# A change to a kernel

A Trainium2 kernel in raw Bass. Each change is traced through the code before it is run; then its result is given, and at the end why.

## The inputs

From the reference program:

~~~python
D_MODEL = 1024
BATCH = 1
SEQ = 256
DEPTH = 2
D_POOL = D_MODEL // 2
POOL_WINDOWS = (2, 4, 8, 16)
N_POOL_GROUPS = len(POOL_WINDOWS)
POOL_GROUP = D_POOL // N_POOL_GROUPS
D_ATTN = D_MODEL // 2
HEAD_DIM = 64
N_HEADS = D_ATTN // HEAD_DIM
DILATED_PATTERNS = ((128, 1), (512, 4), (2048, 16))
Q_BLOCK = 128
D_IN = D_POOL + 3 * D_ATTN
D_FF = 2816
N_EXPERTS = 8
TOP_K = 2
D_FF_EXPERT = 3584
EPS = 1e-6
N_DENSE = (DEPTH + 1) // 2
N_MOE = DEPTH // 2
D_MIX = D_MODEL
N_HEADS_A = 4
N_HEADS_B = 4
N_HEADS_C = D_MIX // HEAD_DIM - N_HEADS_A - N_HEADS_B
ROPE_DIM = HEAD_DIM // 4
ROPE_THETA = 500000.0
MOBA_BLOCK = 256
MOBA_TOPK = 3
DSA_TOPK = 256
IDX_HEADS = 8
IDX_DIM = 64
N_MOD = 9
RMS_EPS = 1e-6
NEG = -1e30
D_IN_2 = sum(SPLIT_SIZES)
_drawn_inputs = setup_inputs
def setup_inputs(seed=0):
    out = dict(first_inputs(seed))
    for name, value in second_inputs(seed + 1).items():
        if name != "x":
            out[name + "_2"] = value
    return out
def setup_inputs(seed=0):
    import zlib
    import numpy as np
    out = dict(_drawn_inputs(seed))
    spreads = {}
    factors = {'b_ada_2': 2.671, 'norm_g_2': 2.771, 'qk_g_2': 8.0, 'out_g_2': 4.263}
    for name, (base, spread) in spreads.items():
        noise = np.random.default_rng([zlib.crc32(name.encode()), seed]).standard_normal(out[name].shape)
        drawn = base * np.exp(spread * noise) if base else spread * noise
        out[name] = __import__('jax').numpy.asarray(drawn.astype(out[name].dtype))
    for name, factor in factors.items():
        out[name] = (out[name] * factor).astype(out[name].dtype)
    return out
~~~

## The kernel

This version passes the check below. Parts that the changes do not touch are left out, as marked.

~~~python
from contextlib import ExitStack
import concourse.bass as bass
import numpy as np
from concourse import mybir
P = 128
T = 256
D = 1024
KB = D // P
TT = T // P
D_FF = 2816
D_FFX = 3584
NE = 8
IDX = 8
NS = 4
TILE = 3072
FB = TILE // KB // P
COLS = FB * P
HD = 64
# ... lines 19 to 26 left out
IN1_F, IN1_V = 4, (384, 128)
IN2_F, IN2_V = 7, (384, 384, 264)
IN1 = IN1_F + len(IN1_V)
IN2 = IN2_F + len(IN2_V)
IN_TILES = ([("f", i) for i in range(IN1_F)] + [("v", i) for i in range(len(IN1_V))],
# ... lines 32 to 36 left out
OUTP = -(-KB // FB)
FF = D_FF // P
FX = D_FFX // P
ADA_PER = 2 * MODB // 4
# ... lines 41 to 50 left out
HEAD_AT = {n: i for i, n in enumerate(HEADS)}
SECOND_AT = {n: i for i, n in enumerate(n for n in HEADS if HEADS[n] in FFN_STAGE)}
CAT_ORDER = (0, 1, 2, 3, 4, 5, 6, 7), (4, 5, 6, 7, 0, 1, 2, 3)
CAT_FIRST = 4, 6
# ... lines 55 to 76 left out
def build(nc, x_in, wstream, astream, crow, wpool, wrouter, vectors, consts, out):
# ... lines 78 to 83 left out
    with ctx:
# ... lines 85 to 94 left out
        a_hi = sb("a_hi", [P, KB, T], fp32r)
        a_lo = sb("a_lo", [P, KB, T], fp32r)
        sq = sb("sq", [P, KB, T])
# ... lines 98 to 101 left out
        vtok = sb("vtok", [P, TT, 1032])
        sm = sb("sm", [P, 4, T])
        st_l = [sq[:, 4 * i:4 * i + 3, :].rearrange("p k t -> p (k t)")[:, j * (T + P):(j + 1) * (T + P)]
                for i in range(2) for j in range(2)]
        sm2 = (sm, sq[:, 4:8, :])
# ... lines 107 to 111 left out
        select = (sb("select0", [P, P]), sq[:, 3, :])
# ... lines 113 to 121 left out
        place = sq[:, :, :].rearrange("p e (t c) -> p e t c", t=TT)
        ada_w = proj[:, 0:ADA_SLOTS * D // T, :].rearrange("p k t -> p (k t)").rearrange(
            "p (s n) -> p s n", s=ADA_SLOTS)
        silu_row = vtok[:, 0, 0:D]
        htok = vtok[:, :, 0:D]
# ... lines 127 to 129 left out
        wd_hi, wd_lo = (a.rearrange("p (b d) t -> p b (d t)", b=2) for a in (a_hi, a_lo))
# ... lines 131 to 136 left out
        both = sb("both", [P, 3 * KB + 1])
# ... lines 138 to 141 left out
        wp = proj[:, 16:20, :].rearrange("p (g h) (i f) -> p (g h i) f", g=4, i=2)
# ... lines 143 to 149 left out
        ps = ctx.enter_context(nc.psum_tensor("ps", [P, 8, 512], fp32))
# ... lines 151 to 164 left out
        consts_loaded = sem("consts_loaded")
# ... lines 166 to 187 left out
        in_ready = sem("in_ready")
        in_copied = sem("in_copied")
        d_ready = sem("d_ready")
        z_ready = sem("z_ready")
# ... lines 192 to 272 left out
            instruction.then_inc(chain[name], 1)
            engine.wait_ge(chain[name], counts[name])
        def chunks_before(f):
            return f * FF - (FF if f > 1 else 0)
        def moe_tile(n):
            return (STARTS[MOE_STAGE] + n) % NS, 16 * ((STARTS[MOE_STAGE] + n) // NS + 1)
        GATHER, SCATTER, TURN = (8, 11), (3, 6), (14, 17, 20, 23)
        UP = 2 * KB * P
        def ffn_loop(n):
            lead = 2 + (n - 3) % NS
            return lead, (n - 1 - lead) // NS
        def in_units(m):
            f, v = (IN1_F * FB, len(IN1_V) * TT) if m < 2 else (IN2_F * FB, len(IN2_V) * TT)
            return f, v
        UNITS_BEFORE = [0]
        for m in range(4):
            UNITS_BEFORE.append(UNITS_BEFORE[-1] + sum(in_units(m)))
        def up_part(c):
            return 2 * c - 1 if c else 0
        def down_part(c, n):
            return 2 * n - 1 if c == n - 1 else 2 * c + 2
        UNITS = []
        for tiles in IN_TILES:
            units = []
            for i, (kind, j) in enumerate(tiles):
# ... lines 298 to 303 stand in the diff
        not_last = {}
        n_ready = 0
        for m in range(4):
            for u in range(sum(in_units(m))):
                n_ready += not unit_tile(m, u)[1]
                not_last[m, u] = n_ready
        def wait_unit(engine, m, u):
            i, last = unit_tile(m, u)
            if last:
                engine.wait_ge(split_used, i + 1)
            else:
                engine.wait_ge(in_ready, not_last[m, u])
        def stick_bank(n):
            return (0, 1, 6, 7)[n % 4]
        def index_bank(i):
            return 4 + (i % 2 if i < 8 else i % 4)
        def head_part(n, half):
            if HEADS[n] in FFN_STAGE:
                return slice(half * D, (half + 1) * D)
            cut = UP if n else TILE // 2
            return slice(half * cut, cut + half * (TILE - cut))
        def norm_at(n):
            return n - (n > 4)
        def head_half(n, k):
            if HEADS[n] not in FFN_STAGE and n:
# ... lines 329 to 332 left out
        for stage in Y_STAGE:
            if stage == MOE_STAGE:
                continue
            for k in range(KB):
                last = k == KB - 1 or (stage not in FFN_STAGE and k % FB == FB - 1)
                done += not last
                Y_COUNT[stage, k] = (last, SPLITS[stage + 1] if stage in FFN_STAGE
                                     else SPLITS[stage] + k // FB + 1) if last else (last, done)
        block = ctx.enter_context(nc.Block())
        @block.sync
        def _(sp):
# ... lines 344 to 349 left out
            for dst, src in ((cst[:, :], consts), (wp[:, :, :], wpool), (wr[:, :, :], wrouter)):
                sp.dma_start(dst, src).then_inc(consts_loaded, 16)
# ... lines 352 to 367 left out
        def _(pool):
# ... lines 369 to 375 left out
            def norm(n):
                for i in range(3):
                    pool.wait_ge(sq_ready, KB * norm_at(n) + 2 * i + 2)
                    nc.gpsimd.tensor_tensor(sq[:, 2 * i, :], sq[:, 2 * i, :], sq[:, 2 * i + 1, :], ALU.add)\
# ... lines 380 to 393 left out
            def windows(m):
                pool.wait_ge(in_copied, UNITS_BEFORE[m] + 4)
                if m == 0:
                    pool.wait_ge(consts_loaded, 16 * 3)
                src = upad
                for i, step in enumerate((1, 2, 4, 8)):
                    dst = win[i % 2]
                    after(pool, "pool", nc.gpsimd.tensor_tensor(
                        dst[:, i:4, 16:16 + T], src[:, i:4, 16:16 + T],
                        src[:, i:4, 16 - step:16 - step + T], ALU.add))
                    after(pool, "pool", nc.gpsimd.tensor_scalar(
                        sq[:, i, 16:T], dst[:, i, 32:16 + T], 0.5 / step, None, ALU.mult))
                    after(pool, "pool", nc.gpsimd.tensor_tensor(
                        sq[:, i, 0:16], dst[:, i, 16:32], C("invcnt")[:, i * 16:(i + 1) * 16], ALU.mult))
                    src = dst
                nc.gpsimd.tensor_tensor(sq[:, 0:4, :], sq[:, 0:4, :], upad[:, :, 16:16 + T],
                                        ALU.subtract).then_inc(d_ready, 1)
            def ropes(m):
                n = len(PAIRS) * (m - 2)
                for i, (b, w) in enumerate(PAIRS):
# ... lines 414 to 460 left out
        def _(act):
            act.wait_ge(x_loaded, 16 * 2)
            act.wait_ge(const_set, 4)
            def head(n, half, unused=True):
# ... lines 465 to 469 left out
                nc.scalar.activation(w_hi[:, q % 2, at], ring[:, STARTS[stage] % NS, at], ACT.Copy)\
                    .then_inc(head_hi, 1)
            def norm(n):
# ... lines 473 to 478 left out
                for k in range(KB):
                    if n:
                        act.wait_ge(x_ready, KB * (n - 1 - (n == 5)) + k + 1)
                    nc.scalar.activation(sq[:, k, :], xT[:, k, :], ACT.Square,
                                         scale=both[:, KB + k:KB + k + 1] if n == 5 else D ** -0.5)\
# ... lines 484 to 503 left out
                elif n >= 5:
                    for k in range(KB):
# ... lines 506 to 510 left out
                        nc.scalar.activation(a_hi[:, k, :], sq[:, k, :], ACT.Identity, bias=shift)\
# ... lines 512 to 522 left out
                    nc.scalar.activation(hT[:, k, :], xT[:, k, :], ACT.Square).then_inc(final_sq, 1)
            def second(n, half):
                stage, at = HEADS[n], slice(half * D, (half + 1) * D)
                r, q = (STARTS[stage] + 1) % NS, (SPLITS[stage] + 1) % 2
                act.wait_ge(split_used, SPLITS[stage])
                act.wait_ge(tile_in[r], 16 * ((STARTS[stage] + 1) // NS + 1))
                return nc.scalar.activation(w_hi[:, q, at], ring[:, r, at], ACT.Copy)
            def split_input(name, src, ready, before):
                for k in range(KB):
                    act.wait_ge(ready, before + k + 1)
                    nc.scalar.activation(a_hi[:, k, :], src[:, k, :], ACT.Copy).then_inc(ah_ready, 1)
            def hi(stage, i, a, b):
                act.wait_ge(tile_in[(STARTS[stage] + i) % NS], 16 * ((STARTS[stage] + i) // NS + 1))
                q = SPLITS[stage] + i
                nc.scalar.activation(w_hi[:, q % 2, a:b], ring[:, (STARTS[stage] + i) % NS, a:b], ACT.Copy)\
                    .then_inc(hi_ready, 1)
            def hi_tile(stage, i):
                if i < STREAM[stage]:
                    for h in range(2):
                        hi_half(stage, i, h)
            def hi_half(stage, i, h):
                q = SPLITS[stage] + i
                if q >= 2:
                    act.wait_ge(split_used, q - 1)
                hi(stage, i, h * TILE // 2, (h + 1) * TILE // 2)
# ... lines 548 to 564 stand in the diff
                            dst, scale = upad[:, at, 16:16 + T], 1.0
# ... lines 566 to 572 stand in the diff
                        elif m >= 2 and i + 2 == STREAM[stage]:
                            hi_tile(stage + 1, 0)
                    if m >= 2:
                        between_units(m, n)
            def between_units(m, n):
                if n == 7:
                    act.wait_ge(in_copied, UNITS_BEFORE[m] + 8)
                    nc.scalar.activation(sq[:, :, :], proj[:, 0:8, :], ACT.Square, scale=HD ** -0.5)\
                        .then_inc(qsq_ready, 1)
                if n == 9:
                    act.wait_ge(qss_ready, m - 1)
                    nc.scalar.activation(norm_s[0:16, 0, :], SS[0:16, 0:T], ACT.Sqrt, bias=vec[0:16, EPS_AT:EPS_AT + 1])\
                        .then_inc(qstd_ready, 1)
                    nc.scalar.preload_act_table_set("natural_log_exp_and_others")
                for i in INDEX_JOBS.get(n, ()):
                    nk, at = P * (i // 8 + 1), 16 * (m - 2) + i
                    act.wait_ge(il_ready, at + 1)
                    if at >= 8:
                        act.wait_ge(ir_used, at - 7)
                    nc.scalar.activation(relu_l[:, i % 8, 0:nk], ps[:, index_bank(i), 0:nk], ACT.Relu)\
                        .then_inc(ir_ready, 1)
            def softmax_units(m, block0, between):
                for i in range(5):
                    if i < 4:
                        u, nk = 4 * m + i, P * (i % 2 + 1)
# ... lines 598 to 603 left out
                    if i > 0:
# ... lines 605 to 608 left out
                        nc.scalar.activation(
                            pT[:, :, 0:tt + 1, :],
                            ps[:, 2:4, :].rearrange("p b (h k t) -> p (b h) k t", h=2, k=TT)[:, :, 0:tt + 1, :],
                            ACT.Copy).then_inc(pt_copied, 1)
# ... lines 613 to 617 left out
                        nc.scalar.activation(
                            cat[:, b:b + 2, tt * P:(tt + 1) * P],
                            ps[:, 4 + u % 2, 0:T].rearrange("p (b t) -> p b t", b=2), ACT.Copy)\
                            .then_inc(o_copied, 1)
                        if tt == 1:
                            act.wait_ge(o_copied, u + 1)
                            if m < 2:
                                squares, scale = (proj[:, 12:14, :] if b == 4 else sq[:, 0:2, :]), 1.0
                            else:
                                squares, scale = cat_sq[:, b:b + 2, :], HD ** -0.5
                            nc.scalar.activation(squares, cat[:, b:b + 2, :], ACT.Square, scale=scale)\
# ... lines 629 to 631 left out
            def first_root(m):
                act.wait_ge(css_ready, 2 * m + 1)
                if m < 2:
                    nc.scalar.activation(proj[:, 14, :], SS[:, 0:T], ACT.Sqrt, scale=1.0 / 512, bias=V("eps"))\
                        .then_inc(cstd_ready, 1)
                else:
                    nc.scalar.activation(sq[0:16, 0, :], SS[0:16, 0:T], ACT.Sqrt, bias=vec[0:16, EPS_AT:EPS_AT + 1])\
                        .then_inc(cstd_ready, 1)
            def second_root(m):
                act.wait_ge(css_ready, 2 * m + 2)
                if m < 2:
                    nc.scalar.activation(proj[:, 15, :], ps[:, 7, 0:T], ACT.Sqrt, scale=1.0 / 512, bias=V("eps"))\
                        .then_inc(cstd_ready, 1)
                else:
                    nc.scalar.activation(sq[0:16, 1, :], SS[0:16, T:2 * T], ACT.Sqrt, bias=vec[0:16, EPS_AT:EPS_AT + 1])\
                        .then_inc(cstd_ready, 1)
            def cat_hi(m, part):
                for p in part:
                    k = CAT_ORDER[m // 2][p]
                    act.wait_ge(cat_ready, KB * m + p + 1)
                    nc.scalar.activation(a_hi[:, k, :], cat[:, k, :], ACT.Copy).then_inc(ah_ready, 1)
            def cat_norm(m):
                cat_hi(m, range(4, CAT_FIRST[m // 2]))
                second_root(m)
                cat_hi(m, range(CAT_FIRST[m // 2], KB))
                if m < 2:
# ... lines 658 to 666 stand in the diff
                                                 ps[:, 6 + j, :].rearrange("p (b t) -> p b t", b=2),
                                                 ACT.Copy).then_inc(z_copied, 1)
                    if i == 1:
                        act.wait_ge(z_copied, 2 * (m + 1))
                        nc.scalar.activation(sq[:, 0:4, :], cat[:, 0:4, :], ACT.Square).then_inc(csq_ready, 1)
                    if i in (1, 2, 3):
                        hi_half(IN_STAGE[m] + 1, (i - 1) // 2, (i - 1) % 2)
                    if i == 4:
                        cat_hi(m, range(4))
                softmax_units(m, 4, between)
                cat_norm(m)
            def mixer2(m):
                in_copies(m)
                for h in range(10):
                    n = 8 * (m - 2) + h
                    if h < 8:
                        act.wait_ge(zt_ready, n + 1)
                        if n >= 4:
                            act.wait_ge(sp_ready, n - 3)
                        z = ps[:, stick_bank(n), 0:T + P]
                        term = st_l[n % 4]
                        after(act, "act", nc.scalar.activation(term, z, ACT.Abs))
                        after(act, "act", nc.scalar.activation(term, term, ACT.Exp, scale=-1.0))
                        nc.scalar.activation(term, term, ACT.Ln, bias=1.0).then_inc(l_ready, 1)
                    if h > 1:
# ... lines 692 to 695 left out
                        nc.scalar.activation(st_d[:, g % 2, 3, :], st_d[:, g % 2, 1, :], ACT.Exp,
                                             scale=-1.0).then_inc(a_exp, 1)
                        if h % 2 and h >= 5:
                            copy_sticks(m, (h - 2) // 2 - 1)
                def between(i):
                    if i == 0:
                        copy_sticks(m, 3)
                        act.wait_ge(co_copied, 4 * (m - 1))
                        nc.scalar.activation(cat_sq[:, 4:8, :], cat[:, 4:8, :], ACT.Square, scale=HD ** -0.5)\
# ... lines 705 to 711 left out
            def copy_sticks(m, pair):
                act.wait_ge(co_ready, 8 * (m - 2) + 2 * pair + 2)
                nc.scalar.activation(cat[:, 4 + pair, :], ps[:, 4 + pair % 2, 0:T], ACT.Copy)\
                    .then_inc(co_copied, 1)
            def ffn(f, n):
                base, stage = chunks_before(f), FFN_STAGE[f]
                q0, i0 = SPLITS[stage], STARTS[stage]
                def chunk(c, r=0, last=False):
                    s, nx = (i0 + c) % NS, (i0 + c + 1) % NS
                    rt_ = 16 // NS
                    if c and not last:
                        act.wait_ge(gu_ready, r + (base + c))
                        act.wait_ge(tile_in[nx], r * rt_ + 16 * ((i0 + c + 1) // NS + 1))
                        nc.scalar.activation(w_hi[:, (q0 + c + 1) % 2, 0:UP], ring[:, nx, 0:UP], ACT.Copy)\
# ... lines 726 to 732 left out
                    nc.scalar.activation(w_hi[:, (q0 + c) % 2, UP:TILE], ring[:, s, UP:TILE], ACT.Copy)\
# ... lines 734 to 745 left out
                for c in range(lead, n - 1):
                    chunk(c)
                    if f == 2 and c == FINAL_AT:
                        act.wait_ge(final_ss, 1)
                        nc.scalar.activation(norm_s[:, 0, :], SS[:, T:2 * T], ACT.Sqrt, scale=1.0 / D, bias=V("eps"))\
                            .then_inc(final_std, 1)
                chunk(n - 1, last=True)
            def up_hi_half(n, r, half):
                s, n_in = moe_tile(n)
                act.wait_ge(tile_in[s], r * (16 * FX // NS) + n_in)
                nc.scalar.activation(up_hi[:, n % 2, half * D:(half + 1) * D], ring[:, s, half * D:(half + 1) * D],
                                     ACT.Copy).then_inc(xup_hi, 1)
            def down_hi(n, r):
                s, n_in = moe_tile(n)
                act.wait_ge(tile_in[s], r * (16 * FX // NS) + n_in)
                nc.scalar.activation(wd_hi[:, n % 2, :], ring[:, s, UP:TILE], ACT.Copy).then_inc(xdown_hi, 1)
# ... lines 762 to 775 left out
            def tokens(n_e, r, half, bank):
                act.wait_ge(xg_ready, r * 2 + (2 * n_e + half + 1))
                nc.scalar.activation(he_hi[:, n_e % 2, 4 * half:4 * half + 4, :],
                                     ps[:, bank, :].rearrange("p (k c) -> p k c", k=4), ACT.Copy)\
                    .then_inc(xg_hi, 1)
            def moe_fast():
                def expert(n_e, r, last=False):
                    for c in range(FX):
# ... lines 784 to 794 left out
                        nc.scalar.activation(hid_hi[:, n % 2, 0:CAP], ps[:, 6, 0:CAP], ACT.Copy)\
# ... lines 796 to 798 left out
                        if n_e and c < 2:
                            act.wait_ge(xdown_done, r * FX + (n_e * FX + 2))
                            nc.scalar.activation(ye[:, c * 512:(c + 1) * 512],
                                                 ps[:, 2 * ((n_e - 1) % 2) + c, :], ACT.Copy).then_inc(ye_ready, 1)
                        for half in range(2):
                            if not last and c == GATHER[half] + 1:
                                tokens(n_e + 1, r, half, 7)
                        if n_e == 0 and c - 1 in TURN:
                            i = TURN.index(c - 1)
                            act.wait_ge(gp_ready, i + 1)
                            nc.scalar.activation(scatter[:, 2 * i:2 * i + 2, :],
                                                 ps[:, 7, :].rearrange("p (e t) -> p e t", e=2),
                                                 ACT.Copy).then_inc(gp_copied, 1)
# ... lines 812 to 816 left out
                for c in range(2):
                    nc.scalar.activation(ye[:, c * 512:(c + 1) * 512], ps[:, 2 * ((NE - 1) % 2) + c, :], ACT.Copy)\
                        .then_inc(ye_ready, 1)
            def moe():
                tokens(0, 0, 0, 6)
                tokens(0, 0, 1, 7)
# ... lines 823 to 836 left out
            for i in range(4):
                act.wait_ge(ht_ready, i + 1)
                nc.scalar.activation(htok[:, i // 2, (i % 2) * 512:(i % 2 + 1) * 512], ps[:, 4 + i % 2, :],
                                     ACT.Copy).then_inc(ht_copied, 1)
# ... lines 841 to 851 left out
        def _(dve):
# ... lines 853 to 860 left out
            def norm(n):
# ... lines 862 to 864 left out
                elif n < 3:
# ... lines 866 to 881 left out
                def scaled(k):
# ... lines 883 to 886 left out
                    else:
                        by = both[:, 2 * KB + k:2 * KB + k + 1] if n == 5 else gs[:, n - 5, k:k + 1]
                        nc.vector.scalar_tensor_tensor(sq[:, k, :], xT[:, k, :], by, norm_s[:, 1, :],
                                                       ALU.mult, ALU.mult).then_inc(normed, 1)
                def rest(k):
                    dve.wait_ge(ah_ready, KB * e + k + 1)
                    if n >= 5:
                        dve.wait_ge(normed, KB * (n - 5) + k + 1)
                        at = s_at(k)
                        nc.vector.scalar_tensor_tensor(
                            a_lo[:, k, :], sq[:, k, :], mod[:, (n - 5) // 3, at:at + 1], a_hi[:, k, :],
                            ALU.add, ALU.subtract).then_inc(as_ready, 1)
                    else:
                        dve.wait_ge(h_ready, KB * n + k + 1)
                        nc.vector.tensor_tensor(a_lo[:, k, :], hT[:, k, :], a_hi[:, k, :],
# ... lines 902 to 979 left out
            def cat_norm(m):
                first = CAT_FIRST[m // 2]
                e = SPLIT_INPUTS.index(f"c{m}")
                def root(g):
# ... lines 984 to 986 left out
                    else:
                        nc.vector.reciprocal(sq[0:16, g, :], sq[0:16, g, :]).then_inc(root_ready, 1)
# ... lines 989 to 998 left out
                def rest(p):
# ... lines 1000 to 1002 left out
                    nc.vector.tensor_tensor(a_lo[:, k, :], cat[:, k, :], a_hi[:, k, :],
                                            ALU.subtract).then_inc(as_ready, 1)
                root(0)
                for p in range(first):
# ... lines 1007 to 1009 left out
                for p in range(first):
                    rest(p)
                root(1)
                scaled(first)
                for p in range(first + 1, KB):
# ... lines 1015 to 1023 left out
            def mixer1(m):
                lo_tiles(IN_STAGE[m], range(2, STREAM[IN_STAGE[m]]))
                dve.wait_ge(consts_loaded, 16 * 3)
# ... lines 1027 to 1029 left out
            def mixer2(m):
# ... lines 1031 to 1052 left out
                def indexed(i):
# ... lines 1054 to 1061 left out
                    nc.vector.scalar_tensor_tensor(select[tt][:, 0:nk], relu_l[:, i % 8, 0:nk],
                                                   vtok[:, tt, i % 8:i % 8 + 1], so_far,
# ... lines 1064 to 1083 left out
                dve.wait_ge(in_copied, UNITS_BEFORE[m] + 17)
# ... lines 1085 to 1254 left out
            def tokens(n_e, r, half, bank):
                dve.wait_ge(xg_hi, r * 2 + (2 * n_e + half + 1))
                at = slice(4 * half, 4 * half + 4)
                nc.vector.tensor_tensor(he_lo[:, n_e % 2, at, :],
                                        ps[:, bank, :].rearrange("p (k c) -> p k c", k=4),
                                        he_hi[:, n_e % 2, at, :], ALU.subtract).then_inc(xg_lo, 1)
            def moe_fast():
# ... lines 1262 to 1268 left out
                def spot(dst, row, _, signal, e, tt):
                    nc.vector.tensor_scalar(dst[:, e, tt, :], C("slots"), rt[:, 1, tt, e:e + 1],
                                            rt[:, row, tt, e:e + 1], ALU.is_equal, ALU.mult).then_inc(signal, 1)
                def add(n_e, r, half, bank):
# ... lines 1273 to 1275 left out
                    nc.vector.tensor_tensor(x4, x4, ps[:, bank:bank + 2, :].rearrange("p b (h t) -> p (b h) t", h=2),
                                            ALU.add).then_inc(ys_added, 1)
                def expert(n_e, r, last=False):
                    for c in range(FX):
# ... lines 1280 to 1293 left out
                        for half in range(2):
                            if n_e and c == SCATTER[half] + 1:
                                add(n_e - 1, r, half, 2 * ((n_e - 1) % 2))
                            if not last and c == GATHER[half] + 1:
                                tokens(n_e + 1, r, half, 7)
# ... lines 1299 to 1310 left out
            def moe():
# ... lines 1312 to 1314 left out
                tokens(0, 0, 0, 6)
                tokens(0, 0, 1, 7)
# ... lines 1317 to 1366 left out
            def modulation(g):
                cols = slice(g * ADA_PER, (g + 1) * ADA_PER)
                dve.wait_ge(ada_used, (g + 1) * ADA_PER)
                after(dve, "dve", nc.vector.tensor_tensor(mod_all[:, cols], mod_all[:, cols],
                                                          V("b_ada", g * ADA_PER, ADA_PER), ALU.add))
                for n in ((0,), (1, 2), (3,), (4, 5))[g]:
                    l, j = divmod(n, 3)
                    scale = mod[:, l, (3 * j + 1) * KB:(3 * j + 2) * KB]
                    nc.vector.scalar_tensor_tensor(gs[:, n, :], scale, 1.0, V("norm_g", n * KB, KB),
# ... lines 1376 to 1412 left out
        def _(pe):
            mm = nc.tensor.matmul
            pe.wait_ge(x_loaded, 16 * 2)
            pe.wait_ge(const_set, 4)
            def mm3(o, stationary, moving, start, stop):
                mm(o, stationary[0], moving[0], start=start, stop=False, skip_group_check=True)
                mm(o, stationary[0], moving[1], start=False, stop=False, skip_group_check=True)
                return mm(o, stationary[1], moving[0], start=False, stop=stop, skip_group_check=True)
            def parts(stage, i, a, b):
                q = (SPLITS[stage] + i) % 2
                return w_hi[:, q, a:b], w_lo[:, q, a:b]
# ... lines 1424 to 1428 left out
            def norm(n):
                for i, k in enumerate((0, 2, 6, 4, 7)):
# ... lines 1431 to 1434 left out
                    ins = mm(SS[:, 0:T], ones[:, :], sq[:, k, :], start=i == 0, stop=i == 4)
                ins.then_inc(ss_ready, 1)
                if n in HEADS:
                    if n == 5:
                        final_sum(0)
                    for _ in range(4 if n == 5 else 8):
                        mm(ps[:, 7, 0:T], ones[:, :], xT[:, 0, :] if n == 0 else C("cos"), start=True, stop=True)
            def final_sum(k0):
                for k in range(k0, k0 + 4):
                    pe.wait_ge(final_sq, k + 1)
                    ins = mm(SS[:, T:2 * T], ones[:, :], hT[:, k, :], start=k == 0, stop=k == KB - 1,
                             skip_group_check=True)
                return ins
            def wait_head(n, k):
                half = head_half(n, k)
                if half is not None:
                    pe.wait_ge(head_lo, 2 * HEAD_AT[n] + half + 1)
                wait_input(f"n{n}", k)
            def wait_h(n, k):
                pe.wait_ge(h_ready, KB * n + k + 1)
            def inproj(m, n):
                u = UNITS_BEFORE[m]
                stage = IN_STAGE[m]
                for b in range(FB):
                    if u + b >= 4:
                        pe.wait_ge(in_copied, u + b - 3)
                for k in range(KB):
                    wait_head(n, k)
                    for b in range(FB):
                        at = k * COLS + b * P
                        ins = mm3(ps[:, (u + b) % 4, 0:T], parts(stage, 0, at, at + P),
                                  (a_hi[:, k, :], a_lo[:, k, :]), k == 0, k == KB - 1)
                        if k == KB - 1:
# ... lines 1468 to 1491 stand in the diff
                    pe.wait_ge(qsq_ready, l + 1)
                    head_sums(qss_ready, sq, range(KB))
                for j in ROPE_JOBS.get(n, ()):
                    b, w = PAIRS[j]
                    i = len(PAIRS) * l + j
                    if b < KB:
                        pe.wait_ge(qk_ready, 8 * l + b + w)
                    else:
                        pe.wait_ge(in_copied, UNITS_BEFORE[m] + b + w)
                    if j == 1:
                        pe.wait_ge(qstd_ready, l + 1)
                    if i >= 2:
                        pe.wait_ge(rope_ready, i - 1)
                    mm(ps[:, 7 - j % 2, 0:w * T], C("rot"), proj[:, b:b + w, :], start=True, stop=True)\
                        .then_inc(rot_ready, 1)
                for p in SPREAD_JOBS.get(n, ()):
                    pe.wait_ge(root_ready, 3 * l + 1)
                    if p >= 2:
                        pe.wait_ge(qk_ready, 8 * l + 2 * p - 2)
                    for b in (2 * p, 2 * p + 1):
                        ins = mm(ps[:, 4 + p % 2, (b % 2) * T:(b % 2 + 1) * T], C("spread")[0:16, b * P:(b + 1) * P],
                                 norm_s[0:16, 1, :], start=True, stop=True)
                    ins.then_inc(spread_ready, 1)
                for i in INDEX_JOBS.get(n, ()):
                    at = 16 * l + i
# ... lines 1517 to 1521 left out
                    elif i == 8:
                        pe.wait_ge(rope_ready, len(PAIRS) * (l + 1))
                        pe.wait_ge(ir_ready, at)
                    elif i >= 12:
                        pe.wait_ge(ir_ready, at - 3)
                    elif 2 <= i < 8:
                        pe.wait_ge(ir_ready, at - 1)
                    mm(ps[:, index_bank(i), 0:P * (tt + 1)], proj[r:r + HD, 8 + j // 2, tt * P:(tt + 1) * P],
                       proj[r:r + HD, 12, 0:P * (tt + 1)], start=True, stop=True).then_inc(il_ready, 1)
            def outproj(m):
# ... lines 1532 to 1535 left out
                for p, k in enumerate(CAT_ORDER[m // 2]):
# ... lines 1537 to 1545 left out
                    for b in range(FB):
                        at = k * COLS + b * P
                        ins = mm3(Y[:, b, :], parts(stage, 0, at, at + P),
                                  (a_hi[:, k, :], a_lo[:, k, :]), p == 0 and b % 2 == 0, p == KB - 1)
# ... lines 1550 to 1553 left out
                for i in range(1, OUTP):
                    for b in range(min(FB, KB - i * FB)):
                        for k in range(KB):
# ... lines 1557 to 1559 left out
                            ins = mm3(Y[:, i * FB + b, :], parts(stage, i, at, at + P),
                                      (a_hi[:, k, :], a_lo[:, k, :]), k == 0, k == KB - 1)
                        ins.then_inc(split_used if Y_COUNT[stage, i * FB + b][0] else y_done, 1)
            def fill(bank, n):
                for _ in range(n):
                    mm(ps[:, bank, 0:T], ones[:, :], C("cos"), start=True, stop=True)
            def scores(u, tt, qb, kb):
                nk = P * (tt + 1)
                if u:
                    pe.wait_ge(s_used, u)
                for h in range(4):
                    r = (h % 2) * HD
                    ins = mm(ps[:, h % 2, (h // 2) * T:(h // 2) * T + nk],
                             proj[r:r + HD, qb + h // 2, tt * P:(tt + 1) * P],
                             proj[r:r + HD, kb + h // 2, 0:nk], start=True, stop=True)
                ins.then_inc(s_ready, 1)
            def turned(u, tt):
                pe.wait_ge(p_ready, u + 1)
                for i in range(4):
                    for kt in range(tt + 1):
                        at = (i % 2) * T + kt * P
                        ins = nc.tensor.transpose(ps[:, 2 + i // 2, at:at + P],
                                                  sm2[u % 2][:, i, kt * P:(kt + 1) * P], C("ident"))
                ins.then_inc(pt_ready, 1)
            def values(u, tt, v0):
                pe.wait_ge(pt_copied, u + 1)
                if u >= 2:
                    pe.wait_ge(o_copied, u - 1)
                for h in range(4):
                    r = (h % 2) * HD
                    for kt in range(tt + 1):
                        ins = mm(ps[r:r + HD, 4 + u % 2, (h // 2) * P:(h // 2 + 1) * P],
                                 vtok[:, kt, v0 + h * HD:v0 + (h + 1) * HD], pT[:, 2 * (h % 2) + h // 2, kt, :],
                                 start=kt == 0, stop=kt == tt)
# ... lines 1594 to 1605 stand in the diff
                        if m >= 2 and u == 0:
                            pe.wait_ge(arg_ready, 8 * (m - 1))
                            pe.wait_ge(co_copied, 4 * (m - 1))
                        if u == 2 and m < 2:
                            pe.wait_ge(o_copied, 4 * m + 1)
                            fill(4, 1)
                        turned(4 * m + u, u % 2)
                        if u:
                            sums(m, u - 1)
                        if u == 0:
                            fill(4, 1)
                        if u >= 2:
                            pe.wait_ge(o_copied, 4 * m + u - 1)
# ... lines 1619 to 1624 stand in the diff
                    pe.wait_ge(csq_ready, 3 * m + max(part, 1))
                    if part < 2:
                        ins = column_sums(SS[:, 0:T], sq[:, 2 * part:2 * part + 2, :], part == 0, part == 1)
                    else:
                        ins = column_sums(ps[:, 7, 0:T], proj[:, 12:14, :] if part == 2 else sq[:, 0:2, :],
                                          part == 2, part == 3)
                    if part % 2:
                        ins.then_inc(css_ready, 1)
                elif part < 2:
                    pe.wait_ge(csq_ready, 3 * m + part + 1)
                    head_sums(css_ready, cat_sq, ((4, 5, 6, 7), (0, 1))[part], part == 0, part == 1)
                elif part == 3:
                    pe.wait_ge(csq_ready, 3 * m + 3)
                    head_sums(css_ready, cat_sq, (2, 3), at=T)
            def column_sums(o, squares, start=True, stop=True):
                for b in range(2):
                    ins = mm(o, ones[:, :], squares[:, b, :], start=start and b == 0, stop=stop and b == 1)
                return ins
            def cat_spread(m, g):
                l = m - 2
                pe.wait_ge(root_ready, 3 * l + g + 2)
                for p in ((0, 1, 2, 3, 4, 5), (6, 7))[g]:
                    k = CAT_ORDER[1][p]
                    ins = mm(ps[:, (0, 1, 7, 6)[p // 2], (k % 2) * T:(k % 2 + 1) * T],
                             C("spread")[0:16, k * P:(k + 1) * P], sq[0:16, g, :], start=True, stop=True)
                    if p % 2:
# ... lines 1651 to 1665 stand in the diff
                for i, b in enumerate(blocks):
                    ins = mm(SS[0:16, at:at + T], C("headsel")[:, b * 16:(b + 1) * 16], squares[:, b, :],
                             start=first and i == 0, stop=last and i == len(blocks) - 1,
                             skip_group_check=True)
                if last:
                    ins.then_inc(ready, 1)
            def mixer2(m, n):
                l = m - 2
                inproj(m, n)
                pe.wait_ge(in_copied, UNITS_BEFORE[m + 1])
                pe.wait_ge(rope_ready, len(PAIRS) * (l + 1))
                pe.wait_ge(ir_ready, 16 * (l + 1))
                def logits(h):
                    nn = 8 * l + h
                    r, b = (h % 2) * HD, h // 2
                    if h >= 4:
                        pe.wait_ge(sp_ready, nn - 3)
                    z = ps[:, stick_bank(nn), :]
                    mm(z[:, 0:T], proj[r:r + HD, 17 + b, 0:P], proj[r:r + HD, 13 + b, :],
                       start=True, stop=True)
                    mm(z[:, T:T + P], proj[r:r + HD, 17 + b, P:T], proj[r:r + HD, 13 + b, P:T],
                       start=True, stop=True).then_inc(zt_ready, 1)
                def weigh(h):
                    nn = 8 * l + h
                    r, b = (h % 2) * HD, h // 2
# ... lines 1691 to 1696 left out
                    mm(o[:, 0:T], vtok[:, 0, v0:v0 + HD], st_d[:, nn % 2, 3, 0:T], start=True, stop=False)
                    mm(o[:, P:T], vtok[:, 1, v0:v0 + HD], st_d[:, nn % 2, 3, T:T + P], start=False,
# ... lines 1699 to 1701 left out
                for h in range(10):
# ... lines 1703 to 1705 left out
                    if h == 8:
                        pe.wait_ge(sp_ready, 8 * (l + 1))
                        scores(4 * m, 0, 0, 2)
                    if h < 8:
# ... lines 1710 to 1715 left out
                        mm(a[:, 0:T], C("after"), spm[:, 0:T], start=True, stop=False)
                        mm(a[:, P:T], ones[:, :], spm[:, T:T + P], start=False, stop=True)
                        mm(a[:, T:T + P], C("after"), spm[:, T:T + P], start=True, stop=True)\
# ... lines 1719 to 1723 left out
            def ffn(f, n, norm_n):
                base, stage = chunks_before(f), FFN_STAGE[f]
                q0 = SPLITS[stage]
                def up(c, r=0):
# ... lines 1728 to 1731 left out
                    for k, g in [(k, g) for k in range(KB) for g in range(2)] if c < 2 else \
# ... lines 1733 to 1740 left out
                        ins = mm3(ps[:, 4 + c % 2, g * T:(g + 1) * T], parts(stage, c, at, at + P),
                                  (a_hi[:, k, :], a_lo[:, k, :]), k == 0 and (c > 1 or g == 0), k == KB - 1)
                    ins.then_inc(gu_ready, 1)
                def down(c, r=0):
                    pe.wait_ge(hid_ready, r + (base + c + 1))
                    pe.wait_ge(split_ready, r * 2 + (2 * q0 + down_part(c, n) + 1))
                    for d in range(KB):
                        at = UP + d * P
                        ins = mm3(Y[:, d, :], parts(stage, c, at, at + P),
# ... lines 1750 to 1767 left out
            def router():
                for tt in range(TT):
                    for k in range(KB):
                        if tt == 0:
                            wait_h(3, k)
                        ins = mm(ps[:, 6, tt * NE:(tt + 1) * NE], hT[:, k, tt * P:(tt + 1) * P],
# ... lines 1774 to 1786 left out
                mm(ps[:, 7, 0:NE], before, m0, start=True, stop=True)
                mm(ps[:, 7, NE:2 * NE], before, m1, start=True, stop=False)
                mm(ps[:, 7, NE:2 * NE], ones[:, :], m0, start=False, stop=True)
                mm(ps[:, 7, 2 * NE:3 * NE], ones[:, :], m0, start=True, stop=False)
                mm(ps[:, 7, 2 * NE:3 * NE], ones[:, :], m1, start=False, stop=True).then_inc(pos_ready, 1)
                pe.wait_ge(ht_copied, 4)
            def moe_wide():
                t0 = STARTS[MOE_STAGE]
                def up(j, c, n_in):
# ... lines 1796 to 1799 left out
                    for g in range(2):
                        for k in range(KB):
                            ins = mm(ps[:, 4 + b, g * T:(g + 1) * T], w[:, k, g, :], hT[:, k, :],
                                     start=k == 0, stop=k == KB - 1)
                    ins.then_inc(gu_wide, 1)
                def down(j, c, first=False):
# ... lines 1806 to 1808 left out
                    for d in range(KB):
                        ins = mm(Y[:, d, :], w[:, d, :], hid[:, b, :], start=first and d % 2 == 0,
                                 stop=False, skip_group_check=True)
                    ins.then_inc(tile_used, 1)
                with nc.tensor.Fori(0, NE) as e:
                    pe.wait_ge(diag_wide, e + 1)
                    for tt in range(TT):
                        ins = mm(ps[:, 6, tt * P:(tt + 1) * P], ones[:, :], diag[:, tt * P:(tt + 1) * P],
# ... lines 1817 to 1821 left out
                    for c in range(NS):
                        up(c, *at(c))
                        if c:
                            down(c - 1, at(c - 1)[0], first=c == 1)
# ... lines 1826 to 1831 left out
            def gather(n_e, r, half, bank):
                for k in range(4 * half, 4 * half + 4):
                    for tt in range(TT):
                        moving = (place[:, n_e, tt, :] if isinstance(r, int) else
                                  place[:, bass.ds(r + n_e, 1), tt, :].rearrange("p a c -> p (a c)"))
                        ins = mm(ps[:, bank, (k % 4) * CAP:(k % 4 + 1) * CAP],
                                 htok[:, tt, k * P:(k + 1) * P], moving, start=tt == 0, stop=tt == TT - 1)
                ins.then_inc(xg_ready, 1)
            def moe_fast():
# ... lines 1841 to 1844 left out
                def up(n, r, first=False):
                    b, n_e = n % 2, n // FX
                    pe.wait_ge(xmul_ready, r * FX + (n + 1))
                    for k in range(KB):
# ... lines 1849 to 1852 left out
                        if k == 4 and not first:
                            turn(n - 1, r)
                        at = slice(k * T, (k + 1) * T)
                        ins = mm3(ps[:, 4 + b, 0:T], (he_hi[:, n_e % 2, k, :], he_lo[:, n_e % 2, k, :]),
                                  (up_hi[:, b, at], up_lo[:, b, at]), k == 0, k == KB - 1)
                    ins.then_inc(xup_done, 1)
                def down(n, r):
                    b, c, bank = n % 2, n % FX, 2 * (n // FX % 2)
                    pe.wait_ge(xhid_lo, r * FX + (n + 3))
                    pe.wait_ge(tile_used, r * FX + (STARTS[MOE_STAGE] + n + 1))
                    for i, (h, w) in enumerate(((hid_hi, wd_hi), (hid_hi, wd_lo), (hid_lo, wd_hi))):
                        for half in range(2):
                            ins = mm(ps[:, bank + half, :], h[:, b, 0:CAP], w[:, b, half * D // 2:(half + 1) * D // 2],
                                     start=c == 0 and i == 0, stop=c == FX - 1 and i == 2, skip_group_check=True)
                    ins.then_inc(xdown_done, 1)
                def scatter_half(n_e, r, half, bank):
                    for d in range(4 * half, 4 * half + 4):
                        moving = (scatter[:, n_e, :] if isinstance(r, int) else
                                  scatter[:, bass.ds(r + n_e, 1), :].rearrange("p a t -> p (a t)"))
                        ins = mm(ps[:, bank + d % 4 // 2, (d % 2) * T:(d % 2 + 1) * T], ye[:, d * P:(d + 1) * P],
                                 moving, start=d % 2 == 0, stop=True, skip_group_check=True)
                    ins.then_inc(ys_ready, 1)
                def expert(n_e, r, last=False):
                    for c in range(FX):
# ... lines 1877 to 1884 left out
                        for half in range(2):
# ... lines 1886 to 1892 left out
                            if not last and c == GATHER[half]:
                                if half:
                                    pe.wait_ge(xg_lo, r * 2 + (2 * n_e + 3))
                                elif n_e == 0:
                                    pe.wait_ge(place_ready, 2 * TT)
                                elif n_e == 1:
# ... lines 1899 to 1913 left out
                up(0, 0, first=True)
# ... lines 1915 to 1962 left out
        at, w = CONST[name]
# ... lines 1964 to 1981 left out
    for tt in range(TT):
# ... lines 1983 to 2004 left out
def kernel(**inputs):
# ... lines 2006 to 2009 left out
    at = 0
# ... lines 2011 to 2052 left out
    args = {k: nc.dram_tensor(k, v.shape, mybir.dt.float32, kind="ExternalInput").ap()
            for k, v in host.items()}
    out = nc.dram_tensor("out", (P, KB, T), mybir.dt.float32, kind="ExternalOutput").ap()
# ... lines 2056 to 2059 left out
~~~

## The check

Each version is built for the chip and then run in the instruction-level simulator with its race detector on. The run must end, and the outputs must be finite and agree with the reference within bounds. A version can fail by a data race, a semaphore race, a deadlock, NaN or inf, wrong values, a read of memory that it has not written, or a refusal by the build. The simulator fills memory that was never written with NaN and refuses most reads of bytes that still belong to an earlier tile. The race detector takes semaphore waits and drains, with what follows from them, as order. Queue order serves between TensorE's matmuls and transposes, except in the row-tile case below; on another engine it does not order a compute instruction's write after an earlier compute instruction's read, whatever the distance. It also counts as data races, when nothing orders them, two engines on one PSUM bank and 32-partition quadrant, reads included; two matmuls from different row tiles of one tiling mode into one bank and quadrant; and two Pool instructions in which different Q7 cores both read or both write the same 16 partitions, the cores being counted from each operand's start partition. A wait on an engine's compute instruction covers its earlier compute instructions. Most reads of SBUF or PSUM bytes last written under another tensor's name are refused, padding included.

## Change 1, to the kernel above

~~~diff
--- before.py
+++ after.py
@@ -298,6 +298,8 @@
                 n = FB if kind == "f" else TT
                 units += [(i, kind, FB * j + b if kind == "f" else (j, b), b == n - 1) for b in range(n)]
             UNITS.append(units)
+        def unit_bank(m, n):
+            return n - 10 if m < 2 and n >= IN1_F * FB else (UNITS_BEFORE[m] + n) % 4
         def unit_tile(m, u):
             i, _, _, last = UNITS[m // 2][u]
             return SPLITS[IN_STAGE[m]] + i, last
@@ -548,17 +550,17 @@
             def hi_outproj(stage):
                 for i in range(2, OUTP):
                     hi_tile(stage, i)
-            def in_copies(m):
-                if m < 2:
+            def in_copies(m, first=0, end=None):
+                if m < 2 and not first:
                     nc.scalar.preload_act_table_set("natural_log_exp_and_others")
                 stage = IN_STAGE[m]
-                for n, (i, kind, at, last) in enumerate(UNITS[m // 2]):
-                    u = UNITS_BEFORE[m] + n
+                for n, (i, kind, at, last) in list(enumerate(UNITS[m // 2]))[first:end]:
+                    bank = unit_bank(m, n)
                     wait_unit(act, m, n)
                     if kind == "v":
                         cols, (v, tt) = IN_COLS[m // 2], at
                         a, b = sum(cols[:v]), sum(cols[:v + 1])
-                        nc.scalar.activation(vtok[:, tt, a:b], ps[:, u % 4, 0:b - a], ACT.Copy)\
+                        nc.scalar.activation(vtok[:, tt, a:b], ps[:, bank, 0:b - a], ACT.Copy)\
                             .then_inc(in_copied, 1)
                     else:
                         if m < 2 and at < 4:
@@ -566,7 +568,7 @@
                         else:
                             isq = (4 <= at < 8) if m < 2 else (13 <= at < 17)
                             dst, scale = proj[:, at, :], (HD ** -0.5 if isq else 1.0)
-                        nc.scalar.activation(dst, ps[:, u % 4, 0:T], ACT.Copy, scale=scale).then_inc(in_copied, 1)
+                        nc.scalar.activation(dst, ps[:, bank, 0:T], ACT.Copy, scale=scale).then_inc(in_copied, 1)
                     if last:
                         if i + 2 < STREAM[stage]:
                             hi_tile(stage, i + 2)
@@ -658,9 +660,10 @@
                     hi_half(IN_STAGE[m] + 1, 1, 1)
                 hi_outproj(IN_STAGE[m] + 1)
             def mixer1(m):
-                in_copies(m)
+                in_copies(m, end=14)
                 def between(i):
                     if i == 0:
+                        in_copies(m, first=14)
                         for j in range(2):
                             act.wait_ge(z_ready, 2 * m + j + 1)
                             nc.scalar.activation(cat[:, 2 * j:2 * j + 2, :],
@@ -1468,24 +1471,40 @@
                             ins.then_inc(split_used if b == FB - 1 else in_ready, 1)
                 for n, (i, kind, at, last) in enumerate(UNITS[m // 2]):
                     if i:
-                        u = UNITS_BEFORE[m] + n
-                        pe.wait_ge(in_copied, max(u - 3, 1))
+                        u, bank = UNITS_BEFORE[m] + n, unit_bank(m, n)
+                        pe.wait_ge(in_copied, UNITS_BEFORE[m] + min(n - 1, 12) if m < 2 and kind == "v" else max(u - 3, 1))
                         b = (at - FB * (at // FB)) if kind == "f" else at[1]
                         for k in range(KB):
                             if b == 0:
                                 wait_half(stage, i, k)
                             if kind == "f":
                                 a = k * COLS + b * P
-                                ins = mm3(ps[:, u % 4, 0:T], parts(stage, i, a, a + P),
+                                ins = mm3(ps[:, bank, 0:T], parts(stage, i, a, a + P),
                                           (a_hi[:, k, :], a_lo[:, k, :]), k == 0, k == KB - 1)
                             else:
                                 cols = IN_COLS[m // 2][at[0]]
                                 tokens = slice(b * P, (b + 1) * P)
-                                ins = mm3(ps[:, u % 4, 0:cols], (a_hi[:, k, tokens], a_lo[:, k, tokens]),
+                                ins = mm3(ps[:, bank, 0:cols], (a_hi[:, k, tokens], a_lo[:, k, tokens]),
                                           parts(stage, i, k * COLS, k * COLS + cols), k == 0, k == KB - 1)
                         ins.then_inc(split_used if last else in_ready, 1)
                     if m >= 2:
                         between_units(m, n)
+                    elif n >= 12:
+                        early_scores(m, n)
+            def early_scores(m, n):
+                if n == 12:
+                    pe.wait_ge(consts_loaded, 16 * 3)
+                    pe.wait_ge(in_copied, UNITS_BEFORE[m] + 12)
+                    scores(4 * m, 0, 4, 8)
+                if n == 13:
+                    scores(4 * m + 1, 1, 4, 8)
+                if n == 14:
+                    pe.wait_ge(d_ready, m + 1)
+                    for g in range(4):
+                        ins = mm(ps[:, 6 + g // 2, (g % 2) * T:(g % 2 + 1) * T], wp[:, 4 * m + g, :],
+                                 sq[:, g, :], start=True, stop=True)
+                        if g % 2:
+                            ins.then_inc(z_ready, 1)
             def between_units(m, n):
                 l = m - 2
                 if n == 8:
@@ -1594,12 +1613,12 @@
                 ins.then_inc(o_ready, 1)
             def attend(m, q0, k0):
                 step = 4 if m >= 2 else 2
-                for u in range(-1, 4):
+                for u in range(-1 if m >= 2 else 0, 4):
                     if u < 2:
                         v = u + 2
                         scores(4 * m + v, v % 2, q0 + step * (v // 2), k0 + step * (v // 2))
-                        if u < 1:
-                            if m >= 2 and u < 0:
+                        if m >= 2 and u < 1:
+                            if u < 0:
                                 pe.wait_ge(co_copied, 4 * (m - 2) + 3)
                             fill(4, 2)
                     if u >= 0:
@@ -1619,6 +1638,8 @@
                             fill(4 + u % 2, 1 if m < 2 and u == 2 else 2)
                         if m >= 2 and u == 3:
                             cat_spread(m, 0)
+                        if m < 2 and u == 0:
+                            pe.wait_ge(in_copied, UNITS_BEFORE[m + 1])
                         values(4 * m + u, u % 2, (IDX if m >= 2 else 0) + 256 * (u // 2))
             def sums(m, part):
                 if m < 2:
@@ -1651,15 +1672,6 @@
                         ins.then_inc(spread_ready, 1)
             def mixer1(m, n):
                 inproj(m, n)
-                pe.wait_ge(in_copied, UNITS_BEFORE[m + 1])
-                pe.wait_ge(consts_loaded, 16 * 3)
-                scores(4 * m, 0, 4, 8)
-                pe.wait_ge(d_ready, m + 1)
-                for g in range(4):
-                    ins = mm(ps[:, 6 + g // 2, (g % 2) * T:(g % 2 + 1) * T], wp[:, 4 * m + g, :],
-                             sq[:, g, :], start=True, stop=True)
-                    if g % 2:
-                        ins.then_inc(z_ready, 1)
                 attend(m, 4, 8)
                 outproj(m)
             def head_sums(ready, squares, blocks, first=True, last=True, at=0):
~~~

### Trace

1. The hunks in order.
 - `unit_bank(m, n)` is new: PSUM bank of an input unit.
 - ACT `in_copies` gains `first`/`end` and reads `ps[:, bank, ...]`.
 - ACT `mixer1` copies units 0 to 13, then 14 and 15 in `between(0)`.
 - PE `inproj` writes the new banks, with a new `in_copied` wait for "v" units, and calls `early_scores` for m < 2.
 - `early_scores` issues scores 0 and 1 (banks 0, 1) and the z matmuls (banks 6, 7).
 - `attend` starts at u = 0 for m < 2; the `fill(4, 2)` calls stay only for m >= 2.
 - A wait `in_copied >= UNITS_BEFORE[m + 1]` precedes `values` at u = 0.
 - PE `mixer1` loses its own `in_copied`, `consts_loaded`, scores and z block.

2. Numbers. FB = 3072/8/128 = 3, so m < 2 has 12 "f" units (n = 0..11) and 2·2 = 4 "v" units (n = 12..15). `UNITS_BEFORE` is 0, 16, 32, 59, 86. Since 0 and 16 are multiples of 4, "f" unit n uses bank n % 4, and units 12, 13, 14, 15 use banks 2, 3, 4, 5. For m >= 2 the bank is unchanged. Units 12 and 14 are each 384 or 128 columns wide, so every output fits one bank of 512 fp32.

3. Are the banks free when "v" units write? n = 12 waits `UNITS_BEFORE + min(11, 12)` = 11 copies: unit 10, the last in bank 2, is copied. n = 13 waits 12: unit 11 in bank 3 is copied. n = 14 and 15 wait 12 and use banks 4 and 5, last used by earlier stages whose results already fed the norm. For n = 4..11, `u - 3` covers the unit four earlier. These close.

4. Scores 0 at n = 12: `in_copied >= UNITS_BEFORE + 12` means banks 0 and 1 are read out and proj blocks 4..11 (q and k) are written. `consts_loaded` moved along with it. Bank 2 (unit 12) is a different bank from 0 and 1, so ACT may read it meanwhile.

5. Does `scores(4m + 1)` at n = 13 deadlock on `s_used >= 4m + 1`? PE has already issued unit 13 with its `split_used` increment. ACT stops in_copies at `end=14`, so it needs units 12 and 13 only, then enters the softmax. The tile 5 hi split was issued at n = 11 and waits for `split_used` of tile 3. DVE runs `lo_tiles(IN_STAGE[m], range(2, ...))` before the rest of `mixer1`. Nothing needed for unit 0 of the softmax waits on unit 14. The unit closes without a cycle.

6. n = 14: PE waits `d_ready >= m + 1`; Pool's `windows` needs `in_copied >= UNITS_BEFORE[m] + 4`, long met. z goes to banks 6 and 7, and `z_ready` rises by 2 per m, as `act.wait_ge(z_ready, 2 * m + j + 1)` expects. Softmax unit 1 may now write `sm2[1]` = `sq[:, 4:8, :]` while Pool writes `sq[:, 0:4]`: disjoint. The definitions of `win` are left out.

7. ACT `between(0)`: waits unit 14 (`in_ready`), unit 15 (`split_used`), then z. PE issues 14, z, 15 with no wait on softmax unit 1 in between. No cycle. The `preload_act_table_set` is skipped on the second call, and Copy is in every table set per the Trainium skill's ScalarE page.

8. `attend` for m = 0 and u = 0: first `scores(4m + 2)`, which waits `s_used >= 4m + 2`; then `turned(4m, 0)`, which waits `p_ready >= 4m + 1` and writes banks 2 and 3. Were units 12 and 13 copied out of those banks? ACT copies both before any softmax work in its order. Softmax probabilities for unit 0 pass through ACT, so a wait on that result covers the earlier copies. This closes as far as the printed order goes.

9. Next at u = 0, after `turned`, stands the untouched line `if u == 0: fill(4, 1)`. `fill` does `mm(ps[:, bank, 0:T], ones[:, :], C("cos"), ...)`, a write into bank 4, all four quadrants. Unit 14 now lives in bank 4, and ACT reads it with `nc.scalar.activation(vtok[:, tt, a:b], ps[:, bank, 0:b - a], ACT.Copy)` inside `between(0)`. Is the read before the write? The new wait `pe.wait_ge(in_copied, UNITS_BEFORE[m + 1])` is placed after this fill, just before `values`. So it does not order it.

10. Candidates that could order it, among PE's waits between unit 14 and the fill:
 - unit 15's `in_copied` wait: 12 copies only.
 - `d_ready`: Pool, from the first four units.
 - `wait_half`: the tile split, done before unit 14.
 - `p_ready >= 4m + 1`: unit 0's probabilities. ACT's part for unit 0 precedes `between(0)`, so it says nothing of unit 14's copy.
 - `s_used >= 4m + 2`: softmax unit 1's scores have been read. The increment is in lines left out.

11. On the last candidate: if ACT itself reads the scores of unit 1, that comes after `between(0)` on its queue and the copy of unit 14 is covered. If DVE reads the scores (mask added into `sm2`, with ACT exponentiating from SBUF), DVE can do unit 1 while ACT is still copying unit 14, and nothing orders the fill. The q blocks are scaled already when copied (`HD ** -0.5 if isq`), and `sm2` is a staging buffer; both suggest a DVE pass first, though neither proves it. The change also removes the u = 0 `fill(4, 2)` for m < 2, which stands after the same `scores` call; that fits bank 4 not being safe there.

12. Timing is no help: unit 14's copy normally runs during unit 15's matmuls, but the detector asks for an order. The Trainium skill's PSUM page also names a TensorE write against a ScalarE read of the same bank and quadrant as a collision.

13. Remaining places. `values` at u = 0 writes bank 4 and reads vtok after the 16-copy wait: closed. At u = 1 it writes bank 5 after that too. At u = 2 the fill waits `o_copied`. `sums` starts at u = 1, after z_copied through `csq_ready`. The m >= 2 path keeps its loop from -1 and its fills.

14. Weighing: counts, banks and deadlock close. The one open access is `fill(4, 1)` at u = 0 against the ACT copy of unit 14 in bank 4, with the intended wait one statement too late; only the unseen owner of `s_used` could save it. The forecast is a data race on PSUM bank 4, first met in m = 0.

Verdict before the run: it fails with a data race (chance of passing: 33 in 100).

### Result

The version failed with a data race.

~~~text
PsumBankConflict: PSUM bank conflict (core 0): PE WRITE(ps) and the earlier Activation READ(ps) both use PSUM bank 4, partitions 0-31, and nothing orders them: the earlier instruction is Activation instruction #48 and engine PE is only synchronized with Activation instructions through #47.
Prior Instruction I-645 : ACT Activation wait:S[in_ready]>=10 out=[dt.float32@vtok_set+384:[[2064, 128], [1, 128]]] in=[dt.float32@ps_set+2048:[[4096, 128], [1, 128]], 0, 1, 0] func=ActivationFunctionType.Copy  update:S[in_copied]++1
Current Instruction I-12306 :  PE Matmult out=[dt.float32@ps_set+2048:[[4096, 128], [1, 256]]] in=[dt.float32@cst_set+2688:[[3400, 128], [1, 256]], dt.float32@ones_set:[[128, 128], [1, 128]]] start_tensor_calc=True stop_tensor_calc=True tile_size=(128, 128) tile_position=(0, 0) 
~~~

## Trying a fix

Step 9 found it. PE's matmul over `ones` and `cst` is `fill(4, 1)`; Activation #48 is unit 14's copy (`in_ready>=10`, m = 0), while PE is ordered only through #47. The 16-copy wait must stand before that fill.

~~~diff
--- before.py
+++ after.py
@@ -1633,4 +1633,6 @@
                             sums(m, u - 1)
                         if u == 0:
+                            if m < 2:
+                                pe.wait_ge(in_copied, UNITS_BEFORE[m + 1])
                             fill(4, 1)
                         if u >= 2:
@@ -1639,6 +1641,4 @@
                         if m >= 2 and u == 3:
                             cat_spread(m, 0)
-                        if m < 2 and u == 0:
-                            pe.wait_ge(in_copied, UNITS_BEFORE[m + 1])
                         values(4 * m + u, u % 2, (IDX if m >= 2 else 0) + 256 * (u // 2))
             def sums(m, part):
~~~

The wait reaches 16 or 32 only after units 14 and 15 are copied, so both `fill` in bank 4 and `values` follow those reads. Only one fill lies between the old and new wait, and ACT needs nothing from it, so no cycle arises. Counts stay unchanged. The main remaining risk is a second conflict hidden by this stop, likely around the earlier second softmax unit and the left-out `win` or `s_used` lines. Chance of passing: 82 in 100.

The patched version passed the check.

The run confirms that `fill(4, 1)` was the only access that stopped the check; the patched version was not run on a chip. The patch cures the fault: units 14 and 15 are copied before PE writes bank 4 again. For m < 2 it gives up letting that fill run while ACT still makes these copies. The early scores and z matmuls stay.

## Why change 1 failed

The rule is in the message and in the Trainium skill's PSUM page: TensorE writing while ScalarE reads one bank and quadrant collides, and readers mostly get wrong data. A fill landing before the copy would also replace V columns that `values` reads. A chip can therefore be harmed, depending on timing.

Before the change the units rotated through banks 0 to 3, and `mixer1` waited for all 16 copies before its scores, z matmuls and `attend`.

The trace in hindsight. Step 9 decided it, and step 10 rightly tested the waits in between. Steps 8, 10 and 11 leaned on left-out softmax lines: that probabilities pass through ACT, and which engine raises `s_used`. The result settles the doubt of step 11 as far as needed: no wait before the fill, `s_used` included, covered the copy of unit 14. It does not show which engine raises `s_used`. The patched version passed with the wait moved ahead of the fill, which bears out the fault that step 14 forecast.

To carry over. When a change moves live data into another PSUM bank and delays its copy-out, list every later write to that bank, including filler matmuls whose results nobody uses, and check that the copy is ordered before the first of them that shares a quadrant with the data.
